# A change to a kernel

A Trainium2 kernel in raw Bass. Each change is traced through the code before it is run; then its result is given, and at the end why.

## The inputs

From the reference program:

~~~python
D_MODEL = 1024
BATCH = 1
SEQ = 1024
DEPTH = 1
DEC_BATCH = 8
DEC_SEQ = 4
PAST_LEN = 512
PAGE_SIZE = 128
HEAD_DIM = 64
A_HEADS = 8
A_WIDTH = A_HEADS * HEAD_DIM
CHUNK = 128
B_HEADS = 8
B_KV_HEADS = 4
B_WIDTH = B_HEADS * HEAD_DIM
KV_WIDTH = B_KV_HEADS * HEAD_DIM
MIX_WIDTH = A_WIDTH + B_WIDTH
IDX_HEADS = 4
IDX_DIM = 64
TOPK_MAX = 256
Q_BLOCK = 128
ROPE_THETA = 500000.0
ROT_DIM = HEAD_DIM // 4
ATTN_SCALE = HEAD_DIM ** -0.5
N_GROUPS = 4
EXPERTS_PER_GROUP = 8
N_EXPERTS = N_GROUPS * EXPERTS_PER_GROUP
TOP_K_EXPERTS = 2
D_EXPERT = 512
DEEPNORM_ALPHA = (2.0 * DEPTH) ** 0.25
DEEPNORM_BETA = (8.0 * DEPTH) ** -0.25
LN_EPS = 1e-5
S_AU = A_WIDTH
S_AV = S_AU + A_WIDTH
S_Q = S_AV + B_WIDTH
S_K = S_Q + KV_WIDTH
S_V = S_K + KV_WIDTH
S_QI = S_V + IDX_HEADS * IDX_DIM
S_KI = S_QI + IDX_DIM
IN_WIDTH = S_KI + IDX_HEADS
IN_SPLITS = (S_AU, S_AV, S_Q, S_K, S_V, S_QI, S_KI)
kernel_name = 'hymba_gmlp_dsa_hmoe_step'
~~~

The reference program's inputs, by name, type and shape:

~~~text
x_prompt: float32 [1, 1024, 1024]
x_sample: float32 [8, 4, 1024]
cache_k: float32 [1, 40, 128, 4, 64]
cache_v: float32 [1, 40, 128, 4, 64]
cache_kidx: float32 [1, 40, 128, 64]
page_table: int32 [8, 4]
c_prompt: float32 [1, 1024]
c_sample: float32 [8, 1024]
w_ada: float32 [1, 1024, 6144]
b_ada: float32 [1, 6144]
w_in: float32 [1, 1024, 2372]
a_ln_g: float32 [1, 8, 64]
a_ln_b: float32 [1, 8, 64]
w_spatial: float32 [1, 8, 128, 128]
b_spatial: float32 [1, 8, 128]
w_out: float32 [1, 1024, 1024]
ln1_g: float32 [1, 1024]
ln1_b: float32 [1, 1024]
w_group_router: float32 [1, 1024, 4]
w_expert_router: float32 [1, 1024, 4, 8]
w_gate: float32 [1, 32, 1024, 512]
w_up: float32 [1, 32, 1024, 512]
w_down: float32 [1, 32, 512, 1024]
ln2_g: float32 [1, 1024]
ln2_b: float32 [1, 1024]
~~~

## The kernel

This version passes the check below. Parts that the changes do not touch are left out, as marked.

~~~python
from contextlib import ExitStack
import numpy as np
import concourse.bass as bass
from concourse import mybir
F32 = mybir.dt.float32
I32 = mybir.dt.int32
U32 = mybir.dt.uint32
ALU = mybir.AluOpType
ACT = mybir.ActivationFunctionType
AX = mybir.AxisListType.X
P = 128
D = 1024
DC = D // P
SEQ = 1024
SEQS, DSEQ = 8, 4
NS = SEQS * DSEQ
TILES = SEQ // P
TOK = SEQ + NS
HD = 64
AH = 8
QH, KVH, IH = 8, 4, 4
PAST, PAGE = 512, 128
NPG = PAST // PAGE
# ... lines 24 to 26 left out
NG, EPG = 4, 8
NE = NG * EPG
# ... lines 29 to 32 left out
NEG_INADM = -3.0e38
# ... lines 34 to 37 left out
MAXEXTRA = (2 * TOK) // CAP
SLOTS = NE + MAXEXTRA
GROUPS = [("av", 512), ("au", 0), ("kv", 1536), ("q", 1024)]
IDX_AT, IDX_W = 2048, 4 * HD + HD + IH
SEARCH = 32
# ... lines 43 to 45 left out
def rows(t):
    return P if t < TILES else NS
# ... lines 48 to 92 left out
def step_kernel(nc, a, outs):
# ... lines 94 to 110 left out
    with ExitStack() as keep, ExitStack() as tail:
        def sb(ctx, name, shape, dt=F32):
            return ctx.enter_context(nc.sbuf_tensor(name, shape, dt))
        def sem(ctx, name):
            return ctx.enter_context(nc.semaphore(name))
        psum = keep.enter_context(nc.psum_tensor("psum", [P, 8 * 512], F32))
        bank = [psum[:, 512 * i:512 * (i + 1)] for i in range(8)]
        const = sb(keep, "const", list(table.shape))
        def c(name, r=P):
            n, w = at[name]
            return const[0:r, n:n + w]
        logit = sb(keep, "logit", [P, TILES + 1, NG + NE])
# ... lines 123 to 127 left out
        q_s = sb(tail, "q_s", [NS, QH * HD])
# ... lines 129 to 135 left out
        def at_room(name, offset, shape, dt=F32):
            return nc.alloc_sbuf_tensor_at(name, shape, dt, offset=room_at + offset)
        KB = 1024
# ... lines 139 to 192 left out
        pages = tail.enter_context(ExitStack())
        pt = sb(pages, "pt", [1, SEQS * NPG], I32)
        top = sb(pages, "top", [P, 8])
        st = sb(pages, "st", [P, 2, 4])
        cbuf = at_room("cbuf", 0, [P, 5 * (PAST + DSEQ) + 2 * PAST])
        zero = at_room("zero", 14464, [P, D])
# ... lines 199 to 205 stand in the diff
        d_w = [sem(pages, f"d_w{i}") for i in range(2)]
        d_rw = sem(pages, "d_rw")
        w_o = at_room("w_o", W0, [P, DC, D])
        rw = at_room("rw", S0 + 40 * KB, [P, DC, NG + NE])
# ... lines 210 to 213 left out
        with ExitStack() as ctx:
# ... lines 215 to 250 left out
            s_adamm2 = stage_sem("s_adamm2")
# ... lines 252 to 296 left out
            queue = [("try", 0, i) for i in range(SEARCH)] + [("end", 0, 0)]
            queue += [("pick", t, i) for t in range(2, TILES) for i in range(PICK)]
            began, time = False, 0.0
            for x in LATE:
                ORDER.append(x)
# ... lines 302 to 309 stand in the diff
            def ahead(p):
# ... lines 311 to 355 left out
            with nc.Block() as block:
                @block.sync
                def _(sp):
# ... lines 359 to 380 left out
                    for t in range(2, TILES + 1):
                        sp.wait_ge(s_trf, tr_done(("h", t - 2, 1)))
                        sp.dma_start(x_nat[0:rows(t), t % 2, :], x_tile[t]).then_inc(s_x[t % 2], 16)
# ... lines 384 to 391 left out
                    for t in (TILES - 1, TILES):
                        sp.wait_ge(s_roti, t + 1)
                        sp.dma_start(new_kidx[t], idx_nat[0:rows(t), t % 3, 256:320]).then_inc(s_sti[t % 3], 16)
# ... lines 395 to 404 left out
                    sp.dma_start(pt[:, :], a["page_table"].rearrange("b n -> (b n)").unsqueeze(0)).then_inc(c_pt, 16)
# ... lines 406 to 434 left out
                def _(pool):
                    g = nc.gpsimd
                    count = [0]
                    def then(ins):
                        count[0] += 1
                        ins.then_inc(poolc, 1)
                        pool.wait_ge(poolc, count[0])
# ... lines 442 to 475 left out
                    for t in range(TILES + 1):
# ... lines 477 to 481 left out
                        if t == 1:
                            pool.wait_ge(s_const, 16)
                            pool.wait_ge(s_sp, 16 * (2 + 2 * SEQS))
                            g.tensor_tensor(wsp[:, :, :], wsp[:, :, :], c("tril").unsqueeze(1).to_broadcast([P, AH, P]), ALU.mult).then_inc(s_tril, 1)
# ... lines 486 to 492 left out
                    for n, t in enumerate(TURN):
# ... lines 494 to 498 left out
                        bc = lambda y: y.unsqueeze(2).to_broadcast([r, AH, HD])
# ... lines 500 to 515 left out
                        rotate(k_nat[0:r, n % 2, :].rearrange("p (n d) -> p n d", d=HD), t, r, (KVH,)).then_inc(s_rotk, 1)
                        pool.wait_ge(s_rotk, n + 1)
                        pool.wait_ge(s_ev, EVN[(t, 3)])
                        if t < TILES:
                            rotate(q_tile(t).rearrange("p c (n d) -> p c n d", d=HD), t, r, (4, 2)).then_inc(s_rotq, 1)
                        else:
# ... lines 522 to 527 stand in the diff
                        n = TRN[key]
                        if n >= 2:
                            pe.wait_ge(s_tre[n % 2], n // 2)
                        for col, src in parts:
                            r, w = src.shape[0], src.shape[-1]
                            last = nc.tensor.transpose(bank[n % 2][0:w, col:col + r], src, c("ident", r)[:, 0:r])
# ... lines 534 to 543 left out
                            last = nc.tensor.transpose(bank[BTB[n % 3]][:, col:col + P], src, c("ident"))
# ... lines 545 to 558 left out
                    for kind, t, i in ORDER:
# ... lines 560 to 643 left out
                        elif kind == "ada":
# ... lines 645 to 651 left out
                            last.then_inc(s_adamm2, 1)
# ... lines 653 to 882 left out
                def _(dve):
                    v = nc.vector
                    count = [0]
                    def then(ins):
                        count[0] += 1
                        ins.then_inc(dvec, 1)
                        dve.wait_ge(dvec, count[0])
# ... lines 890 to 953 left out
                    for kind, t, i in ORDER:
                        if kind == "h":
# ... lines 956 to 962 left out
                            else:
                                for j in range(2):
                                    n = TRN[("h", t, j)]
                                    dst = mixT[:, 4 * j:4 * j + 4, SEQ:SEQ + NS].rearrange("p k (s i) -> p k s i", i=DSEQ)
                                    src = bank[n % 2].rearrange("p (k r) -> p k r", k=4)[:, :, 0:NS].rearrange("p k (s i) -> p k s i", i=DSEQ)
# ... lines 968 to 971 left out
                                    v.tensor_tensor(dst, dst, shift, ALU.add).then_inc(s_tre[n % 2], 1)
# ... lines 973 to 994 left out
                        elif kind == "ada" and t % DC == DC - 1:
# ... lines 996 to 998 left out
                            dve.wait_ge(s_adamm2, t + 1)
# ... lines 1000 to 1037 left out
                        elif kind == "pv" and i == 1:
                            q = t
                            t, j, _ = pair(2 * q)
# ... lines 1041 to 1046 left out
        W = P + 16
# ... lines 1048 to 1051 left out
        pnT = cbuf[0:NS, p0 + 2 * NS:p0 + 2 * NS + 2 * W].rearrange("p (j n) -> p j n", j=2)
        prT = cbuf[:, p0 + 2 * NS + 2 * W:p0 + 2 * NS + 2 * W + 2 * NPG * W].rearrange("p (j k n) -> p j k n", j=2, k=NPG)
        c_pad, c_nmx, c_exp, c_pn, c_trp, c_trpe, c_o, c_oe, c_ot, c_out = (
# ... lines 1055 to 1061 stand in the diff
            kipT = at_room("kipT", C0 + 8 * KB, [HD, 4, PAST])
            kpT = at_room("kpT", C0 + 16 * KB, [P, 4, 2, PAST])
# ... lines 1064 to 1070 stand in the diff
            c_qk = sem(ctx, "c_qk")
# ... lines 1072 to 1079 left out
            with nc.Block() as block:
                @block.sync
                def _(sp):
                    for i in range(2):
                        cut = slice(i * 512, (i + 1) * 512)
                        sp.dma_start(w_o[:, 0:4, cut], a["w_out"][0, 0:4 * P, cut].rearrange("(c p) n -> p c n", p=P)).then_inc(d_w[i], 16)
                        for j in range(2):
                            for b in range(2):
                                r0 = 512 + 256 * j + 128 * b
                                sp.dma_start(w_o[64 * b:64 * b + 64, 4 + 2 * j:6 + 2 * j, cut],
                                             a["w_out"][0, r0:r0 + 128, cut].rearrange("(i d) n -> d i n", i=2)).then_inc(d_w[i], 16)
                    sp.dma_start(rw[:, :, 0:NG], a["w_group_router"][0].rearrange("(c p) g -> p c g", p=P)).then_inc(d_rw, 16)
                    sp.dma_start(rw[:, :, NG:NG + NE], a["w_expert_router"][0].rearrange("(c p) g e -> p c (g e)", p=P)).then_inc(d_rw, 16)
                    sp.wait_ge(b_fill, 16 * MAXEXTRA)
# ... lines 1094 to 1105 stand in the diff
                def _(pe):
                    def fill(key, parts):
# ... lines 1108 to 1110 left out
                        for i, src in enumerate(parts):
                            r, m = src.shape
                            last = nc.tensor.transpose(bank[n % 2][0:m, i * r:(i + 1) * r], src, c("ident", r)[:, 0:r])
                        last.then_inc(c_trf, 1)
# ... lines 1115 to 1120 left out
                    def scores(half):
                        f = dict(start=(half == 0), stop=(half == 1))
                        lists = [("ki", 0, isel, bank[2], bank[3])] + [("k", j, qsel[:, j, :, :], bank[4 + j], bank[6 + j]) for j in range(2)]
                        for kind, j, sel, out, out_new in lists:
                            pe.wait_ge(c_tre, CTRN[(kind, SEQ_OF(half, 3), j)] + 1)
                            for g in range(4):
                                s = SEQ_OF(half, g)
                                new = slice(SEQ + s * DSEQ, SEQ + (s + 1) * DSEQ)
                                mine = slice(32 * g, 32 * g + 32)
# ... lines 1130 to 1132 left out
                    pe.wait_ge(c_qz, 3)
                    fill(("q", 0, 0), [qzs[:, h, :] for h in range(QH)])
                    nc.tensor.matmul(bank[3][:, P:P + IH], c("spread", NS), w_i[0:NS, TILES, :], start=True, stop=True).then_inc(c_wr, 1)
                    for i in range(2):
                        pe.wait_ge(c_pg[i], 16 * SEQS * NPG)
# ... lines 1138 to 1148 left out
                def _(act):
                    s_ = nc.scalar
                    def empty(key, dst, src):
                        n = CTRN[key]
                        act.wait_ge(c_trf, n + 1)
                        s_.activation(dst, src(bank[n % 2]), ACT.Copy).then_inc(c_tre, 1)
# ... lines 1155 to 1170 left out
                def _(dve):
                    v = nc.vector
                    count = [0]
                    def then(ins):
                        count[0] += 1
                        ins.then_inc(c_dve, 1)
                        dve.wait_ge(c_dve, count[0])
# ... lines 1178 to 1180 left out
                    for e in range(2):
                        dst = isel[:, :, :].rearrange("p (s e) n -> p e s n", e=2)[:, e, :, 16 * e:16 * e + 16]
                        v.tensor_copy(dst.rearrange("p s (h w) -> p s h w", w=DSEQ), by_seq(qi_s[:, :, :])[:, e]).then_inc(c_sel, 1)
                    then(v.memset(qsel[:, :, :, :], 0.0))
                    dve.wait_ge(c_tre, 1)
                    for j in range(2):
                        for e in range(2):
                            dst = qsel[:, j, :, :].rearrange("p (s e) n -> p e s n", e=2)[:, e, :, 16 * e:16 * e + 16]
                            v.tensor_copy(dst.rearrange("p s (h w) -> p s h w", w=DSEQ), by_seq(qzsT[:, 4 * j:4 * j + 4, :])[:, e]).then_inc(c_sel, 1)
                    dve.wait_ge(c_wr, 1)
                    dve.wait_ge(c_trf, 1)
                    v.tensor_tensor(wsel[:, :], bank[3][:, P:P + IH], c("head"), ALU.mult).then_inc(c_sel, 1)
                    dve.wait_ge(c_sel, 7)
                    v.tensor_reduce(wrow[:, :], wsel[:, :], AX, ALU.add).then_inc(c_sel, 1)
# ... lines 1195 to 1201 left out
        TA = TILES + 1
        def at_route(name, offset, shape):
            return nc.alloc_sbuf_tensor_at(name, shape, F32, offset=route_at + offset)
        with ExitStack() as ctx:
# ... lines 1206 to 1208 left out
            h2T = at_room("h2T", S0 + 24 * KB, [P, DC, P])
# ... lines 1210 to 1212 left out
            vec["scale2"] = nc.alloc_sbuf_tensor_at("scale2", [P, D], F32, offset=bias_base + 8 * KB)
# ... lines 1214 to 1220 stand in the diff
            ex = at_route("ex", 3744, [P, TA])
            ei = at_route("ei", 3808, [P, 2, TA])
            gsum, gw, pw = (at_route(n, 3904 + 64 * i, [P, TA]) for i, n in enumerate(("gsum", "gw", "pw")))
            ohg, gpri, el, pri = (at_route(n, 4096 + 32 * i, [P, EPG]) for i, n in enumerate(("ohg", "gpri", "el", "pri")))
            oh = [at_route(f"oh{k}", 4224 + 32 * k, [P, EPG]) for k in range(2)]
            msum = at_route("msum", 4288, [P, TA, NE])
            prod = at_route("prod", 5440, [P, NE])
            gmax, pm, m1, m2 = (at_route(n, 5568 + 32 * i, [P, 1]) for i, n in enumerate(("gmax", "pm", "m1", "m2")))
# ... lines 1229 to 1245 left out
            d_trf = sem(ctx, "d_trf")
# ... lines 1247 to 1255 stand in the diff
            def x1_of(t, r, b):
                return mixT[:, :, t * P:(t + 1) * P] if t < TILES else wide(z[0:r, b, :])
# ... lines 1258 to 1263 stand in the diff
                    for i in range(2):
                        sp.dma_start(xr[:, i, :], x_tile[DT[i]]).then_inc(d_x[i], 16)
# ... lines 1266 to 1270 left out
                    for n, t in enumerate(DT):
# ... lines 1272 to 1282 left out
                        if n + 2 < TA:
                            sp.dma_start(xr[0:rows(DT[n + 2]), n % 2, :], x_tile[DT[n + 2]]).then_inc(d_x[n % 2], 16)
# ... lines 1285 to 1288 left out
                    sp.wait_ge(d_st[1], 16 * 4)
# ... lines 1290 to 1296 stand in the diff
                            if n >= 1:
                                pe.wait_ge(d_tre, 2 * n - 1 + j)
                            for k in range(4):
# ... lines 1300 to 1327 stand in the diff
                        pe.wait_ge(c_pad, 2)
                        pe.wait_ge(c_pg[2], 16 * SEQS * NPG)
                        for j in range(2):
                            for half in range(2):
                                for k in range(NPG + 1):
# ... lines 1333 to 1341 left out
                    for n, t in enumerate(DT):
# ... lines 1343 to 1353 left out
                        else:
                            for half in range(2):
# ... lines 1356 to 1366 stand in the diff
                            pe.wait_ge(c_oe, 1)
# ... lines 1368 to 1373 stand in the diff
                            prob_transposes(1)
                        if n == 5:
                            prob_values()
                        if n == NSAMP:
                            for half in range(2):
# ... lines 1379 to 1403 stand in the diff
                                act.wait_ge(d_lg, n)
# ... lines 1405 to 1420 stand in the diff
                        if n == 5:
                            act.wait_ge(c_ot, 1)
                            for j in range(2):
                                for b in range(2):
                                    own = slice(b * HD, (b + 1) * HD)
                                    src = bank[7][own, 2 * j * P:2 * (j + 1) * P].rearrange("p (s w) -> p s w", w=32)[:, :, 8 * b:8 * b + 8]
                                    nc.scalar.activation(mixT[own, 4 + 2 * j:6 + 2 * j, SEQ:SEQ + NS].rearrange("p i (s w) -> p i s w", w=DSEQ),
                                                         src.rearrange("p s (i w) -> p i s w", i=2), ACT.Copy).then_inc(c_out, 1)
# ... lines 1429 to 1435 stand in the diff
                    pool.wait_ge(d_v, 16 * 5)
                    g.tensor_tensor(h2[:, 1, :], vec["ln1_b"][:, :], vec["scale2"][:, :], ALU.mult).then_inc(d_gs, 1)
                    pool.wait_ge(d_gs, 1)
                    g.tensor_tensor(vec["shift2"][:, :], vec["shift2"][:, :], h2[:, 1, :], ALU.add).then_inc(d_gs, 1)
                    g.tensor_tensor(vec["scale2"][:, :], vec["scale2"][:, :], vec["ln1_g"][:, :], ALU.mult).then_inc(d_gs, 1)
                    for n, t in enumerate(DT):
                        r, b = rows(t), n % 2
                        pool.wait_ge(d_mv, n + 1)
                        g.tensor_scalar(mv[0:r, b, 1:2], mv[0:r, b, 1:2], EPS, None, ALU.add).then_inc(d_pool, 1)
                        pool.wait_ge(d_pool, 2 * n + 1)
                        g.tensor_tensor(mv[0:r, b, 1:2], mv[0:r, b, 1:2], c("minushalf", r)[:, 0:1], ALU.pow).then_inc(d_rs, 1)
                        if n == TA - 1:
                            continue
                        pool.wait_ge(d_h2, n + 1)
                        x1t = x1_of(t, r, b)
                        g.tensor_tensor(x1t, wide(z[0:r, b, :]), wide(vec["ln1_g"][0:r, :]), ALU.mult).then_inc(d_pool, 1)
                        pool.wait_ge(d_pool, 2 * n + 2)
                        g.tensor_tensor(x1t, x1t, wide(vec["ln1_b"][0:r, :]), ALU.add).then_inc(d_x1, 1)
                @block.vector
                def _(dve):
                    v = nc.vector
                    count = [0]
                    def then(ins):
                        count[0] += 1
                        ins.then_inc(d_dve, 1)
                        dve.wait_ge(d_dve, count[0])
# ... lines 1462 to 1468 left out
                    def mask_scores():
                        then(v.tensor_scalar(sc, sc, NEG_TAKEN, NEG_MASK, ALU.not_equal, ALU.mult))
                        for j in range(2):
                            then(v.tensor_tensor(pr[:, j, :], pr[:, j, :], sc, ALU.add))
                            then(v.tensor_reduce(st[:, j, 0:1], pr[:, j, :], AX, ALU.max))
                            v.tensor_scalar(st[:, j, 1:2], st[:, j, 0:1], -HD ** -0.5, None, ALU.mult).then_inc(c_nmx, 1)
                    def normalise():
                        for j in range(2):
                            dve.wait_ge(c_exp, j + 1)
                            then(v.reciprocal(st[:, j, 3:4], st[:, j, 2:3]))
                            then(v.tensor_scalar(pr[:, j, :], pr[:, j, :], st[:, j, 3:4], None, ALU.mult))
# ... lines 1480 to 1514 stand in the diff
                    select(0, 9)
                    dve.wait_ge(d_v, 16 * 5)
                    for n, t in enumerate(DT):
                        r, b = rows(t), n % 2
# ... lines 1519 to 1550 left out
                        if n == TA - 1:
# ... lines 1552 to 1561 stand in the diff
        weight = sb(keep, "weight", [P, 2, TILES + 1])
        slot = sb(keep, "slot", [P, 2, TILES + 1], I32)
        tokens = sb(keep, "tokens", [P, SLOTS + 1], I32)
# ... lines 1565 to 1580 left out
        with ExitStack() as ctx:
# ... lines 1582 to 1588 left out
            tile_of = sb(ctx, "tile_of", [P, 2, TA])
# ... lines 1590 to 1592 left out
            onetile = sb(ctx, "onetile", [P, 2 * TA, SLOTS + 1])
            below = sb(ctx, "below", [1, MAXEXTRA, NE])
# ... lines 1595 to 1602 stand in the diff
            with nc.Block() as block:
                @block.sync
                def _(sp):
                    for e in range(2):
                        for w, view, n in ((wg, wg_v, "g"), (wu, wu_v, "u"), (wd, wd_v, "d")):
                            sp.dma_start(w[:, e, :, :], view[e]).then_inc(f_w[n][e], 16)
                @block.vector
                def _(dve):
                    v = nc.vector
                    count = [0]
                    def then(ins):
                        count[0] += 1
                        ins.then_inc(e_dve, 1)
                        dve.wait_ge(e_dve, count[0])
                    def bc(x, *shape):
                        return x.to_broadcast(list(shape))
# ... lines 1619 to 1624 stand in the diff
                    total = bank[3][:, 0:NE]
                    then(v.tensor_tensor(over[:, :, :], bc(total.unsqueeze(2), P, NE, NSTEP), bc(c("steps").unsqueeze(1), P, NE, NSTEP), ALU.is_gt))
                    then(v.tensor_reduce(extra[:, :], over[:, :, :], AX, ALU.add))
                    then(v.tensor_tensor_scan(incl[:, :], c("ones")[:, 0:NE], extra[:, :], 0.0, ALU.mult, ALU.add))
                    then(v.scalar_tensor_tensor(out=ebase[:, :], in0=incl[:, :], scalar=float(NE - 1), in1=extra[:, :], op0=ALU.add, op1=ALU.subtract))
                    rank = bank[2][:, 0:TA * NE].rearrange("p (t e) -> p t e", e=NE)
                    picked(rr[:, :, :], bc(rank.unsqueeze(1), P, 2, TA, NE))
                    picked(eb[:, :, :], bc(ebase[:, :].unsqueeze(1).unsqueeze(1), P, 2, TA, NE))
                    limits = c("steps").unsqueeze(1).unsqueeze(1)
                    then(v.tensor_tensor(ge[:, :, :, :], bc(rr[:, :, :].unsqueeze(3), P, 2, TA, NSTEP), bc(limits, P, 2, TA, NSTEP), ALU.is_ge))
                    then(v.tensor_reduce(jj[:, :, :], ge[:, :, :, :], AX, ALU.add))
                    then(v.scalar_tensor_tensor(out=pos_of[:, :, :], in0=jj[:, :, :], scalar=-float(CAP), in1=rr[:, :, :], op0=ALU.mult, op1=ALU.add))
                    then(v.tensor_tensor(eb[:, :, :], eb[:, :, :], jj[:, :, :], ALU.add))
# ... lines 1638 to 1647 stand in the diff
                    then(v.tensor_tensor(below[:, :, :], bc(incl[0:1, :].unsqueeze(1), 1, MAXEXTRA, NE),
                                         bc(c("iota", 1)[:, 0:MAXEXTRA].unsqueeze(2), 1, MAXEXTRA, NE), ALU.is_le))
                    then(v.tensor_reduce(exf[:, 0:MAXEXTRA], below[:, :, :], AX, ALU.add))
                    then(v.tensor_scalar(exf[:, 0:MAXEXTRA], exf[:, 0:MAXEXTRA], float(NE - 1), None, ALU.min))
                    then(v.tensor_copy(exf[:, MAXEXTRA:MAXEXTRA + 1], incl[0:1, NE - 1:NE]))
# ... lines 1653 to 1678 stand in the diff
            REST, HALVES, QUARTERS = CAP - UNIT, P // UNIT, P // (CAP - UNIT)
            xg = sb(ctx, "xg", [CAP, 2, D])
            xgT = sb(ctx, "xgT", [P, 2, DC, CAP])
# ... lines 1682 to 1735 left out
                    last = nc.tensor.transpose(bank[1 if k < 4 else 7][:, (k % 4) * CAP:(k % 4 + 1) * CAP], x[:, k, :], c("ident", CAP)[:, 0:CAP])
# ... lines 1737 to 1751 left out
            with nc.Block() as block:
                @block.sync
                def _(sp):
# ... lines 1755 to 1759 left out
                    with sp.Fori(0, (NE - 2) // 2) as i:
                        for b in range(2):
                            e = 2 * i + b
                            for n, w, used in (("g", wg, f_g2), ("u", wu, f_g2), ("d", wd, f_d2)):
                                src = {"g": wg_v, "u": wu_v, "d": wd_v}[n][bass.ds(e + 2, 1), :, :, :].rearrange("e p k n -> p (e k) n")
                                sp.wait_ge(used, e + 1)
                                sp.dma_start(w[:, b, :, :], src).then_inc(f_w[n][b], 16)
# ... lines 1767 to 1778 left out
                def _(pool):
                    n_extra = count_extras(pool)
                    for e in range(NE + 1):
                        if e >= 2:
                            pool.wait_ge(f_tx, e - 1)
                        nc.gpsimd.indirect_dma_start(out=xg[:, e % 2, :], out_offset=None, in_=h2_dram[:, :],
                                                     in_offset=bass.IndirectOffsetOnAxis(ap=tokens[0:CAP, e:e + 1].bitcast(U32), axis=0)).then_inc(f_x[e % 2], 16)
                    for i in range(1, MAXEXTRA + 1):
                        with pool.If(n_extra > i - 1):
                            pool.wait_ge(f_tx, NE + i - 1)
                            nc.gpsimd.indirect_dma_start(out=xg[:, i % 2, :], out_offset=None, in_=h2_dram[:, :],
                                                         in_offset=bass.IndirectOffsetOnAxis(ap=tokens[0:CAP, NE + i:NE + i + 1].bitcast(U32), axis=0)).then_inc(f_x[i % 2], 16)
                @block.tensor
                def _(pe):
# ... lines 1793 to 1795 left out
                    def expert(e, b, half):
# ... lines 1797 to 1810 left out
                            last = nc.tensor.transpose(bank[0][:, m * P:(m + 1) * P], hid1[:, m * P:(m + 1) * P], c("ident"))
# ... lines 1812 to 1817 left out
                        nc.tensor.transpose(bank[6][:, 0:P], hid2[:, :], c("ident")).then_inc(f_t2, 1)
# ... lines 1819 to 1830 left out
                def _(act):
                    s = nc.scalar
                    def x_part(e, b):
                        act.wait_ge(f_tx, e + 1)
                        s.activation(xgT[:, b, 0:4, :], bank[1][:, 0:4 * CAP], ACT.Copy).then_inc(f_xa, 1)
# ... lines 1836 to 1891 left out
                    def then(ins):
                        done[0] += 1
                        ins.then_inc(f_wt, 1)
                        dve.wait_ge(f_wt, done[0])
# ... lines 1896 to 1903 left out
                            v.tensor_scalar(diag[:, k, t, :], c("ident"), weight[:, k, t:t + 1], None, ALU.mult).then_inc(g_diag, 1)
# ... lines 1905 to 1952 left out
                def _(sp):
                    for t in range(TA):
                        r = rows(t)
                        sp.wait_ge(g_out, t + 1)
                        sp.dma_start(y_tile[t], yo[0:r, t % 4, :]).then_inc(g_st[t % 4], 16)
                    for i in range(4):
                        sp.wait_ge(g_st[i], 16 * len(range(i, TA, 4)))
                @block.gpsimd
                def _(pool):
                    g = nc.gpsimd
                    def gather(t):
                        r = rows(t)
                        if t >= 4:
                            pool.wait_ge(g_f, t - 3)
                        for k, y in enumerate((y1, y2)):
                            g.indirect_dma_start(out=y[0:r, t % 4, :], out_offset=None, in_=ys_dram[:, :],
                                                 in_offset=bass.IndirectOffsetOnAxis(ap=slot[0:r, k, t:t + 1].bitcast(U32), axis=0)).then_inc(g_y[t % 4], 16)
                    for t in range(4):
                        gather(t)
                    for t in range(TA):
                        r, m = rows(t), rstd[0:rows(t), t % 3, :]
                        if t + 4 < TA:
                            gather(t + 4)
                        pool.wait_ge(g_sq, t + 1)
                        g.tensor_scalar(m, m, 1.0 / D, EPS, ALU.mult, ALU.add).then_inc(g_eps, 1)
                        pool.wait_ge(g_eps, t + 1)
                        g.tensor_tensor(m, m, c("minushalf", r)[:, 0:1], ALU.pow).then_inc(g_rs, 1)
                @block.tensor
                def _(pe):
                    pe.wait_ge(g_diag, 2 * TA)
                    for t in range(TA):
                        r = rows(t)
                        pe.wait_ge(g_y[t % 4], 32 * (t // 4 + 1))
                        if t >= 4:
                            pe.wait_ge(g_gated, t - 3)
                        for k, y in enumerate((y1, y2)):
                            for half in range(2):
                                last = nc.tensor.matmul(bank[2 * (t % 4) + half][0:r, :], diag[0:r, k, t, 0:r], y[0:r, t % 4, half * 512:(half + 1) * 512],
                                                        start=(k == 0), stop=(k == 1))
                        last.then_inc(g_f, 1)
                @block.scalar
                def _(act):
                    for t in range(TA):
                        r, x, m = rows(t), x1_of(t), nmean[0:rows(t), t % 3, :]
                        act.wait_ge(g_res, t + 1)
                        if t >= 3:
                            act.wait_ge(g_out, t - 2)
                        nc.scalar.activation(wide(dev[0:r, 0, :]), x, ACT.Copy, accum_out=m).then_inc(g_sum, 1)
                        act.wait_ge(g_sum, t + 1)
                        nc.scalar.activation(m, m, ACT.Copy, scale=-1.0 / D).then_inc(g_mean, 1)
                        act.wait_ge(g_mean, t + 1)
                        if t >= 1:
                            act.wait_ge(g_sq, t)
                        nc.scalar.activation(wide(dev[0:r, 1, :]), x, ACT.Square, bias=m, accum_out=rstd[0:r, t % 3, :]).then_inc(g_sq, 1)
# ... lines 2007 to 2056 left out
~~~

## The check

Each version is built for the chip and then run in the instruction-level simulator with its race detector on. The run must end, and the outputs must be finite and agree with the reference within bounds. A version can fail by a data race, a semaphore race, a deadlock, NaN or inf, wrong values, a read of memory that it has not written, or a refusal by the build. The simulator fills memory that was never written with NaN and refuses most reads of bytes that still belong to an earlier tile.

## Change 1, to the kernel above

~~~diff
--- before.py
+++ after.py
@@ -199,7 +199,9 @@
         k_pg = at_room("k_pg", S0, [P, SEQS * NPG, KVH * HD])
         ki_pg = at_room("ki_pg", S0 + 32 * KB, [P, SEQS * NPG, HD])
         v_pg = at_room("v_pg", W0 + 32 * KB, [P, SEQS * NPG, KVH * HD])
+        qzs = at_room("qzs", 4 * KB, [NS, QH, P])
         b_zero = sem(pages, "b_zero")
+        c_qz = sem(pages, "c_qz")
         b_fill = sem(pages, "b_fill")
         c_pt = sem(pages, "c_pt")
         c_pg = [sem(pages, f"c_pg{i}") for i in range(3)]
@@ -302,8 +304,8 @@
                 began = began or x[0] == "ready"
                 if began:
                     time += COST.get(x[0], 0.0)
-                while queue and time >= (4.0 if queue[0][0] == "try" else 1.3):
-                    time -= 4.0 if queue[0][0] == "try" else 1.3
+                while queue and time >= (5.5 if queue[0][0] == "try" else 1.3):
+                    time -= 5.5 if queue[0][0] == "try" else 1.3
                     ORDER.append(queue.pop(0))
             ORDER += queue + [("mix", TILES - 1, 0), ("kpost", TILES - 1, 0), ("aT", TILES - 2, 0)]
             NA = len(ORDER)
@@ -522,6 +524,13 @@
                             rotate(q_s[:, :].rearrange("p (n d) -> p n d", d=HD), t, r, (QH,)).then_inc(s_rotq, 1)
                         pool.wait_ge(s_rotq, n + 1)
                     gate(TILES)
+                    pool.wait_ge(s_adamm2, 2 * DC)
+                    g.memset(qzs[:, :, :], 0.0).then_inc(c_qz, 1)
+                    pool.wait_ge(c_qz, 1)
+                    dst = qzs[:, :, :].rearrange("p (j b i) w -> p j b i w", j=2, b=2)
+                    src = q_s[:, :].rearrange("p (j b i w) -> p j b i w", j=2, b=2, i=2)
+                    for b in range(2):
+                        g.tensor_copy(dst[:, :, b, :, b * HD:(b + 1) * HD], src[:, :, b, :, :]).then_inc(c_qz, 1)
                 @block.tensor
                 def _(pe):
                     def fill(key, parts):
@@ -1055,7 +1064,6 @@
             sem(pages, n) for n in ("c_pad", "c_nmx", "c_exp", "c_pn", "c_trp", "c_trpe", "c_o", "c_oe", "c_ot", "c_out"))
         with ExitStack() as ctx:
             C0 = W0 + 32 * KB
-            qzs = at_room("qzs", C0, [NS, QH, P])
             qzsT = at_room("qzsT", C0 + 4 * KB, [P, QH, NS])
             qsel = at_room("qsel", C0 + 5 * KB, [P, 2, SEQS, NS])
             isel = at_room("isel", C0 + 7 * KB, [HD, SEQS, NS])
@@ -1064,7 +1072,6 @@
             relw = at_room("relw", C0, [P, L])
             wsel = at_room("wsel", C0 + 2080, [P, IH])
             wrow = at_room("wrow", C0 + 2112, [P, 1])
-            c_qz = sem(ctx, "c_qz")
             c_sel = sem(ctx, "c_sel")
             c_trf = sem(ctx, "c_trf")
             c_tre = sem(ctx, "c_tre")
@@ -1094,12 +1101,7 @@
                 @block.gpsimd
                 def _(pool):
                     g = nc.gpsimd
-                    g.memset(qzs[:, :, :], 0.0).then_inc(c_qz, 1)
-                    pool.wait_ge(c_qz, 1)
-                    dst = qzs[:, :, :].rearrange("p (j b i) w -> p j b i w", j=2, b=2)
-                    src = q_s[:, :].rearrange("p (j b i w) -> p j b i w", j=2, b=2, i=2)
-                    for b in range(2):
-                        g.tensor_copy(dst[:, :, b, :, b * HD:(b + 1) * HD], src[:, :, b, :, :]).then_inc(c_qz, 1)
+                    pool.wait_ge(c_trf, 1)
                     g.memset(prT[:, :, :, P:W], 0.0).then_inc(c_pad, 1)
                     g.memset(pnT[:, :, P:W], 0.0).then_inc(c_pad, 1)
                 @block.tensor
@@ -1214,7 +1216,6 @@
             vec.update({n: nc.alloc_sbuf_tensor_at(n, [P, D], F32, offset=bias_base + 4 * i * KB) for i, n in enumerate(("ln1_g", "ln1_b"))})
             vec_s = {n: nc.alloc_sbuf_tensor_at(n + "_s", [NS, D], F32, offset=kT_base + 4 * i * KB)
                      for i, n in enumerate(("gate1", "shift2", "scale2"))}
-            lgT = at_room("lgT", 12288, [NG + NE, P])
             mk = at_route("mk", 0, [P, 2, TA, NE])
             cum = at_route("cum", 2304, [P, TA + 1, NE])
             gs = at_route("gs", 3584, [P, TA, NG])
@@ -1247,9 +1248,6 @@
             d_tre = sem(ctx, "d_tre")
             d_lg = sem(ctx, "d_lg")
             d_lge = sem(ctx, "d_lge")
-            d_lt = sem(ctx, "d_lt")
-            d_lte = sem(ctx, "d_lte")
-            back = slice(3 * P, 3 * P + NG + NE)
             d_sx = sem(ctx, "d_sx")
             def wide(y):
                 return y.rearrange("p (c n) -> p c n", n=P)
@@ -1258,6 +1256,34 @@
             h2_tile = [h2_dram[t * P:t * P + rows(t), :] for t in range(TA)]
             DT = list(range(TILES - 1)) + [TILES, TILES - 1]
             NSAMP = TILES - 1
+            def one_hot(v, then, dst, x, top, n, scratch):
+                then(v.scalar_tensor_tensor(out=scratch, in0=x, scalar=top, in1=c("first")[:, 0:n], op0=ALU.is_equal, op1=ALU.mult))
+                then(v.tensor_reduce(pm[:, :], scratch, AX, ALU.max))
+                then(v.tensor_scalar(dst, scratch, pm[:, 0:1], None, ALU.is_equal))
+            def route(v, then, m):
+                t = DT[m]
+                G, E = logit[:, t, 0:NG], logit[:, t, NG:NG + NE].rearrange("p (g e) -> p g e", g=NG)
+                then(v.tensor_reduce(gmax[:, :], G, AX, ALU.max))
+                then(v.tensor_scalar(gs[:, t, :], G, gmax[:, 0:1], None, ALU.subtract))
+                one_hot(v, then, ohg[:, 0:NG], G, gmax[:, 0:1], NG, gpri[:, 0:NG])
+                picked = prod[:, :].rearrange("p (g e) -> p g e", g=NG)
+                of_group = ohg[:, 0:NG].unsqueeze(2).to_broadcast([P, NG, EPG])
+                then(v.tensor_tensor(picked, E, of_group, ALU.mult))
+                then(v.tensor_reduce(el[:, :], picked.rearrange("p g e -> p e g"), AX, ALU.add))
+                then(v.tensor_reduce(m1[:, :], el[:, :], AX, ALU.max))
+                one_hot(v, then, oh[0][:, :], el[:, :], m1[:, 0:1], EPG, pri[:, :])
+                then(v.scalar_tensor_tensor(out=el[:, :], in0=oh[0][:, :], scalar=NEG_INADM, in1=el[:, :], op0=ALU.mult, op1=ALU.add))
+                then(v.tensor_reduce(m2[:, :], el[:, :], AX, ALU.max))
+                one_hot(v, then, oh[1][:, :], el[:, :], m2[:, 0:1], EPG, pri[:, :])
+                then(v.tensor_tensor(ex[:, t:t + 1], m2[:, :], m1[:, :], ALU.subtract))
+                for k in range(2):
+                    mine = mk[:, k, t, :].rearrange("p (g e) -> p g e", g=NG)
+                    then(v.tensor_tensor(mine, oh[k][:, :].unsqueeze(1).to_broadcast([P, NG, EPG]), of_group, ALU.mult))
+                    if t == TILES:
+                        then(v.tensor_scalar(mk[:, k, t, :], mk[:, k, t, :], c("valid")[:, t:t + 1], None, ALU.mult))
+                then(v.tensor_tensor(msum[:, t, :], mk[:, 0, t, :], mk[:, 1, t, :], ALU.add))
+                after = DT[m + 1] if m + 1 < TA else TA
+                return v.tensor_tensor(cum[:, after, :], cum[:, t, :], msum[:, t, :], ALU.add)
             with nc.Block() as block:
                 @block.sync
                 def _(sp):
@@ -1290,7 +1316,7 @@
                     sp.wait_ge(d_sx, 16)
                 @block.tensor
                 def _(pe):
-                    def logits(n):
+                    def turn(n):
                         r = rows(DT[n])
                         pe.wait_ge(d_h2, n + 1)
                         for j in range(2):
@@ -1300,28 +1326,24 @@
                                 last = nc.tensor.transpose(bank[j][:, k * P:k * P + r], h2[0:r, n % 2, (4 * j + k) * P:(4 * j + k + 1) * P],
                                                            c("ident", r)[:, 0:r])
                             last.then_inc(d_trf, 1)
+                    def logits(n):
+                        r = rows(DT[n])
                         pe.wait_ge(d_tre, 2 * n + 2)
                         pe.wait_ge(d_rw, 32)
                         if n >= 1:
-                            pe.wait_ge(d_lte, n)
-                        if n == 3:
-                            pe.wait_ge(c_trpe, 2)
+                            pe.wait_ge(d_lge, n)
+                        if n in (3, 4):
+                            pe.wait_ge(c_trpe, 2 * (n - 2))
                         for k in range(DC):
-                            last = nc.tensor.matmul(bank[6][0:NG + NE, 0:r], rw[:, k, :], h2T[:, k, 0:r], start=(k == 0), stop=(k == DC - 1))
+                            last = nc.tensor.matmul(bank[6][0:r, 0:NG + NE], h2T[:, k, 0:r], rw[:, k, :], start=(k == 0), stop=(k == DC - 1))
                         last.then_inc(d_lg, 1)
-                    def turn_back(n):
-                        r = rows(DT[n])
-                        pe.wait_ge(d_lge, n + 1)
-                        if n == 3:
-                            pe.wait_ge(c_trpe, 4)
-                        nc.tensor.transpose(bank[6][0:r, back], lgT[:, 0:r], c("ident", NG + NE)[:, 0:NG + NE]).then_inc(d_lt, 1)
                     def prob_transposes(j):
                         pe.wait_ge(c_pn, j + 1)
                         if j == 1:
                             pe.wait_ge(c_trpe, 2)
                         for k in range(NPG):
                             nc.tensor.transpose(bank[7][:, k * P:(k + 1) * P], pr[:, j, k * P:(k + 1) * P], c("ident"))
-                        pe.wait_ge(*((d_lte, 3) if j == 0 else (d_lge, 4)))
+                        pe.wait_ge(d_lge, 3 + j)
                         nc.tensor.transpose(bank[6][0:NS, (1 + j) * P:(2 + j) * P], pn[:, j, :], c("ident")).then_inc(c_trp, 1)
                     def prob_values():
                         pe.wait_ge(c_trpe, 4)
@@ -1356,11 +1378,11 @@
                                 if n == 0:
                                     pe.wait_ge(d_w[half], 16 * 5)
                                 for k in range(DC):
+                                    if n >= 1 and half == 1 and k == DC - 2:
+                                        turn(n - 1)
                                     last = nc.tensor.matmul(out[half], mixT[:, k, t * P:(t + 1) * P], w_o[:, k, half * 512:(half + 1) * 512],
                                                             start=(k == 0), stop=(k == DC - 1))
                             last.then_inc(d_mm, 1)
-                        if n >= 2:
-                            turn_back(n - 2)
                         if n == 4:
                             prob_transposes(0)
                         if n == 6:
@@ -1368,6 +1390,8 @@
                             for q in range(4):
                                 last = nc.tensor.transpose(bank[7][:, q * P:(q + 1) * P], oN[:, q, :], c("ident"))
                             last.then_inc(c_ot, 1)
+                        if n == NSAMP:
+                            turn(n - 1)
                         if n >= 1:
                             logits(n - 1)
                         if n == 4:
@@ -1379,25 +1403,12 @@
                                 pe.wait_ge(d_parte, half + 1)
                                 last = nc.tensor.matmul(out[half][0:NS, :], c("fold"), part[:, half * 512:(half + 1) * 512], start=True, stop=True)
                             last.then_inc(d_mm, 1)
-                    turn_back(TA - 2)
+                    turn(TA - 1)
                     logits(TA - 1)
-                    turn_back(TA - 1)
                 @block.scalar
                 def _(act):
-                    def logit_rows(n):
-                        r = rows(DT[n])
-                        act.wait_ge(d_lt, n + 1)
-                        nc.scalar.activation(logit[0:r, DT[n], :], bank[6][0:r, back], ACT.Copy).then_inc(d_lte, 1)
-                    def prob_parts(j):
-                        act.wait_ge(c_trp, j + 1)
-                        nc.scalar.activation(prT[:, j, :, 0:P], bank[7].rearrange("p (k n) -> p k n", k=NPG), ACT.Copy).then_inc(c_trpe, 1)
-                        nc.scalar.activation(pnT[:, j, 0:P], bank[6][0:NS, (1 + j) * P:(2 + j) * P], ACT.Copy).then_inc(c_trpe, 1)
                     for n, t in enumerate(DT):
                         r = rows(t)
-                        if n >= 1:
-                            logit_rows(n - 1)
-                        if n == 3:
-                            prob_parts(0)
                         for j in range(2):
                             act.wait_ge(d_trf, 2 * n + j + 1)
                             if n >= 1:
@@ -1405,16 +1416,17 @@
                             nc.scalar.activation(h2T[:, 4 * j:4 * j + 4, 0:r], bank[j].rearrange("p (k r) -> p k r", k=4)[:, :, 0:r],
                                                  ACT.Copy).then_inc(d_tre, 1)
                         act.wait_ge(d_lg, n + 1)
-                        if n >= 1:
-                            act.wait_ge(d_lt, n)
-                        nc.scalar.activation(lgT[:, 0:r], bank[6][0:NG + NE, 0:r], ACT.Copy).then_inc(d_lge, 1)
+                        nc.scalar.activation(logit[0:r, t, :], bank[6][0:r, 0:NG + NE], ACT.Copy).then_inc(d_lge, 1)
                         if n == 1:
                             for j in range(2):
                                 act.wait_ge(c_nmx, j + 1)
                                 nc.scalar.activation(pr[:, j, :], pr[:, j, :], ACT.Exp, bias=st[:, j, 1:2], scale=HD ** -0.5,
                                                      accum_out=st[:, j, 2:3]).then_inc(c_exp, 1)
-                        if n == 3:
-                            prob_parts(1)
+                        if n in (2, 3):
+                            j = n - 2
+                            act.wait_ge(c_trp, j + 1)
+                            nc.scalar.activation(prT[:, j, :, 0:P], bank[7].rearrange("p (k n) -> p k n", k=NPG), ACT.Copy).then_inc(c_trpe, 1)
+                            nc.scalar.activation(pnT[:, j, 0:P], bank[6][0:NS, (1 + j) * P:(2 + j) * P], ACT.Copy).then_inc(c_trpe, 1)
                         if n == 4:
                             act.wait_ge(c_o, 1)
                             nc.scalar.activation(oN[:, :, :], bank[7].rearrange("p (q n) -> p q n", q=4), ACT.Copy).then_inc(c_oe, 1)
@@ -1429,7 +1441,6 @@
                             for half in range(2):
                                 act.wait_ge(d_part, half + 1)
                                 nc.scalar.activation(part[:, half * 512:(half + 1) * 512], bank[2 + 2 * (NSAMP % 2) + half], ACT.Copy).then_inc(d_parte, 1)
-                    logit_rows(TA - 1)
                 @block.gpsimd
                 def _(pool):
                     g = nc.gpsimd
@@ -1480,35 +1491,6 @@
                             v.tensor_tensor(pn[:, j, :].rearrange("p (s n) -> p s n", s=SEQS),
                                             pr[:, j:j + 1, PAST:L].to_broadcast([P, SEQS, DSEQ]),
                                             c("own").unsqueeze(2).to_broadcast([P, SEQS, DSEQ]), ALU.mult).then_inc(c_pn, 1)
-                    def one_hot(dst, x, top, n, scratch):
-                        then(v.scalar_tensor_tensor(out=scratch, in0=x, scalar=top, in1=c("first")[:, 0:n], op0=ALU.is_equal, op1=ALU.mult))
-                        then(v.tensor_reduce(pm[:, :], scratch, AX, ALU.max))
-                        then(v.tensor_scalar(dst, scratch, pm[:, 0:1], None, ALU.is_equal))
-                    def route(m):
-                        t = DT[m]
-                        G, E = logit[:, t, 0:NG], logit[:, t, NG:NG + NE].rearrange("p (g e) -> p g e", g=NG)
-                        dve.wait_ge(d_lte, m + 1)
-                        then(v.tensor_reduce(gmax[:, :], G, AX, ALU.max))
-                        then(v.tensor_scalar(gs[:, t, :], G, gmax[:, 0:1], None, ALU.subtract))
-                        one_hot(ohg[:, 0:NG], G, gmax[:, 0:1], NG, gpri[:, 0:NG])
-                        picked = prod[:, :].rearrange("p (g e) -> p g e", g=NG)
-                        of_group = ohg[:, 0:NG].unsqueeze(2).to_broadcast([P, NG, EPG])
-                        then(v.tensor_tensor(picked, E, of_group, ALU.mult))
-                        then(v.tensor_reduce(el[:, :], picked.rearrange("p g e -> p e g"), AX, ALU.add))
-                        then(v.tensor_reduce(m1[:, :], el[:, :], AX, ALU.max))
-                        one_hot(oh[0][:, :], el[:, :], m1[:, 0:1], EPG, pri[:, :])
-                        then(v.scalar_tensor_tensor(out=el[:, :], in0=oh[0][:, :], scalar=NEG_INADM, in1=el[:, :], op0=ALU.mult, op1=ALU.add))
-                        then(v.tensor_reduce(m2[:, :], el[:, :], AX, ALU.max))
-                        one_hot(oh[1][:, :], el[:, :], m2[:, 0:1], EPG, pri[:, :])
-                        then(v.tensor_tensor(ex[:, t:t + 1], m2[:, :], m1[:, :], ALU.subtract))
-                        for k in range(2):
-                            mine = mk[:, k, t, :].rearrange("p (g e) -> p g e", g=NG)
-                            then(v.tensor_tensor(mine, oh[k][:, :].unsqueeze(1).to_broadcast([P, NG, EPG]), of_group, ALU.mult))
-                            if t == TILES:
-                                then(v.tensor_scalar(mk[:, k, t, :], mk[:, k, t, :], c("valid")[:, t:t + 1], None, ALU.mult))
-                        then(v.tensor_tensor(msum[:, t, :], mk[:, 0, t, :], mk[:, 1, t, :], ALU.add))
-                        after = DT[m + 1] if m + 1 < TA else TA
-                        then(v.tensor_tensor(cum[:, after, :], cum[:, t, :], msum[:, t, :], ALU.add))
                     v.memset(logit[:, TILES, :], 0.0).then_inc(d_dve, 1)
                     v.memset(cum[:, DT[0], :], 0.0).then_inc(d_dve, 1)
                     count[0] += 2
@@ -1552,10 +1534,9 @@
                             x1t = x1_of(t, r, b)
                             then(v.tensor_tensor(x1t, wide(zz), wide(vec["ln1_g"][0:r, :]), ALU.mult))
                             v.tensor_tensor(x1t, x1t, wide(vec["ln1_b"][0:r, :]), ALU.add).then_inc(d_x1, 1)
-                        if n >= 2:
-                            route(n - 2)
-                    for m in (TA - 2, TA - 1):
-                        route(m)
+                        if n >= 1:
+                            dve.wait_ge(d_lge, n)
+                            then(route(v, then, n - 1))
         tail.close()
         vec2 = {n: sb(keep, "v2" + n, [P, D]) for n in ("gate2", "ln2_g", "ln2_b")}
         g_v = sem(keep, "g_v")
@@ -1595,8 +1576,8 @@
             exf = sb(ctx, "exf", [1, MAXEXTRA + 1])
             e_dve = sem(ctx, "e_dve")
             e_exp = sem(ctx, "e_exp")
+            e_m = sem(ctx, "e_m")
             e_tile = sem(ctx, "e_tile")
-            e_onet = sem(ctx, "e_onet")
             e_pre = sem(ctx, "e_pre")
             e_one = sem(ctx, "e_one")
             e_list = sem(ctx, "e_list")
@@ -1619,6 +1600,7 @@
                     def picked(dst, x):
                         then(v.tensor_tensor(prod2[:, :, :, :], mk[:, :, :, :], x, ALU.mult))
                         then(v.tensor_reduce(dst, prod2[:, :, :, :], AX, ALU.add))
+                    route(v, then, TA - 1).then_inc(e_m, 1)
                     experts = c("iota")[:, 0:NE].unsqueeze(1).unsqueeze(1)
                     picked(ei[:, :, :], bc(experts, P, 2, TA, NE))
                     dve.wait_ge(e_pre, 2)
@@ -1638,10 +1620,14 @@
                     then(v.tensor_tensor(ei[:, :, :], ei[:, :, :], eb[:, :, :], ALU.subtract))
                     then(v.scalar_tensor_tensor(out=ei[:, :, :], in0=jj[:, :, :], scalar=0.0, in1=ei[:, :, :], op0=ALU.is_equal, op1=ALU.mult))
                     v.tensor_tensor(tile_of[:, :, :], ei[:, :, :], eb[:, :, :], ALU.add).then_inc(e_tile, 1)
+                    dve.wait_ge(e_tile, 1)
+                    places = onetile[:, :, :].rearrange("p (k t) n -> p k t n", k=2)
+                    then(v.tensor_tensor(places, bc(c("iota")[:, 0:SLOTS + 1].unsqueeze(1).unsqueeze(1), P, 2, TA, SLOTS + 1),
+                                         bc(tile_of[:, :, :].unsqueeze(3), P, 2, TA, SLOTS + 1), ALU.is_equal))
+                    then(v.tensor_tensor(places, places, bc(c("token").unsqueeze(1).unsqueeze(3), P, 2, TA, SLOTS + 1), ALU.mult))
                     for k in range(2):
                         for t in range(TA):
                             v.tensor_scalar(onepos[:, k * TA + t, :], c("iota"), pos_of[:, k, t:t + 1], None, ALU.is_equal).then_inc(e_one, 1)
-                    dve.wait_ge(e_tile, 1)
                     then(v.scalar_tensor_tensor(out=slot_f[:, :, :], in0=tile_of[:, :, :], scalar=float(CAP), in1=pos_of[:, :, :],
                                                 op0=ALU.mult, op1=ALU.add))
                     then(v.tensor_copy(slot[:, :, :], slot_f[:, :, :]))
@@ -1653,26 +1639,20 @@
                     then(v.tensor_copy(exi[:, :], exf[:, :]))
                     dve.wait_ge(e_list, 1)
                     then(v.tensor_copy(tokens[:, :], bank[4][:, 0:SLOTS + 1]))
-                @block.gpsimd
-                def _(pool):
-                    pool.wait_ge(e_tile, 1)
-                    for k in range(2):
-                        for t in range(TA):
-                            nc.gpsimd.tensor_scalar(onetile[:, k * TA + t, :], c("iota")[:, 0:SLOTS + 1], tile_of[:, k, t:t + 1], c("token")[:, t:t + 1],
-                                                    ALU.is_equal, ALU.mult).then_inc(e_onet, 1)
                 @block.scalar
                 def _(act):
+                    act.wait_ge(e_m, 1)
                     nc.scalar.activation(gs[:, :, :], gs[:, :, :], ACT.Exp).then_inc(e_exp, 1)
                     nc.scalar.activation(ex[:, :], ex[:, :], ACT.Exp).then_inc(e_exp, 1)
                 @block.tensor
                 def _(pe):
+                    pe.wait_ge(e_m, 1)
                     flat = lambda y: y.rearrange("p t e -> p (t e)")
                     nc.tensor.matmul(bank[2][:, 0:TA * NE], c("before"), flat(msum[:, :, :]), start=True, stop=False)
                     nc.tensor.matmul(bank[2][:, 0:TA * NE], c("ones"), flat(cum[:, 0:TA, :]), start=False, stop=True).then_inc(e_pre, 1)
                     nc.tensor.matmul(bank[3][:, 0:NE], c("ones"), cum[:, TA, :], start=True, stop=True).then_inc(e_pre, 1)
                     for n in range(2 * TA):
                         pe.wait_ge(e_one, n + 1)
-                        pe.wait_ge(e_onet, n + 1)
                         last = nc.tensor.matmul(bank[4][:, 0:SLOTS + 1], onepos[:, n, :], onetile[:, n, :], start=(n == 0), stop=(n == 2 * TA - 1))
                     last.then_inc(e_list, 1)
         with ExitStack() as ctx:
~~~

### Trace

1. Hunks, in order.
 - qzs moves from C0 to room +4 KB, and c_qz moves to `pages`.
 - The schedule cost of "try" goes from 4.0 to 5.5.
 - The zero-fill and copies of qzs move to the end of the first block's Pool stream, behind `s_adamm2`.
 - The second block's Pool stream keeps only the pad memsets, behind `c_trf`.
 - lgT, d_lt and d_lte go. Logits come out with tokens on partitions, in `bank[6][0:r, 0:36]`.
 - `turn` is split from `logits` and placed inside the matmul stream.
 - ACT evacuates straight to logit. Its probability copies move to n = 2, 3.
 - `route` takes v and then, and lags by one tile. route(8) moves to the next block and increments e_m.
 - onetile moves from Pool to DVE, and e_onet goes.

2. qzs bytes. QH*P*4 = 4096, so the buffer is room 4096..8191. cbuf is (5*516+1024)*4 = 14416 bytes from 0, so qzs lies inside it, clear of zero at 14464. Does anything in cbuf overwrite qzs before PE reads it? The pad memsets now follow `pool.wait_ge(c_trf, 1)`, and the first c_trf increment is on the last of the eight q transposes. Score results come from matmuls that PE issues later, and matmuls complete in program order. Other writers in lines 1155-1201 are left out.

3. The qzs source. Pool rotates q_s at t == TILES and then runs `pool.wait_ge(s_rotq, n + 1)`, so the rotation has landed. The memset is waited with c_qz 1 and the two copies bring it to 3, which is PE's `pe.wait_ge(c_qz, 3)`. The semaphore lives in `pages`, which spans both blocks. The first block's tenant of room 4..8 KB is not printed. The wait for 16 fits `last.then_inc(s_adamm2, 1)`, one increment per ada item, and DVE waits on the same semaphore at t + 1. In the first block PE shows no wait on this Pool tail.

4. The cost 5.5. It only moves entries between others in ORDER, and leftovers are appended by `ORDER += queue + ...`. PE and DVE both walk ORDER. Whether some item needs a pick before it is in lines left out.

5. Coverage of `turn`. n = 1..6 issue turn(0)..turn(5) inside half 1 at k = 6. n = 7 takes the printed `if n == NSAMP: turn(n - 1)`, giving turn(6). n = 8 gives turn(7), and the tail gives turn(8). Each runs once, in order, provided the unprinted branch above `else` is the NSAMP one. The transposes write banks 0 and 1 while the open group is in banks 2 to 5, so has_written bits of that group are not cleared. `last` inside turn is local.

6. Banks 0/1 and h2T. turn(n) waits d_tre 2n-1+j, the evacuation of bank j for n-1. ACT's h2T copy keeps its printed gate under n >= 1, `act.wait_ge(d_lg, n)`. logits(n) waits d_tre 2n+2. For n = 0: d_trf 1, 2, then d_tre 2, then d_lg 1, then d_lge 1.

7. Bank 6. logits(n) waits d_lge n.
 - PE iteration 4: prob_transposes(0) waits d_lge 3 and writes columns 128..255. logits(3) waits d_lge 3 and c_trpe 2, so ACT's pnT read is over.
 - Then prob_transposes(1) waits c_trpe 2 and d_lge 4.
 - logits(4) waits c_trpe 4.
 No PE write meets an ACT read there. logits(3) with start clears bits but not data.
 Bank 7: c_trpe 2, c_trpe 4 and c_oe guard its successive writers.

8. Deadlock around n = 4. ACT n = 2 evacuates logits(2), then waits c_trp 1. PE iteration 4 runs turn(3) first, needing d_tre 5 and 6 (ACT n = 2, before that wait) and d_h2 4. It then needs c_pn 1 from normalise. Could normalise sit behind route(3), which needs d_lge 4 and so logits(3)? The earlier code already needed c_pn before PE iteration 5 gave DVE its next d_mm, so normalise is no later than DVE iteration 4. Route is the last statement of the loop body, after it. ACT n = 1 needs c_nmx, and DVE route(1) needs only d_lge 2, incremented before that wait. No cycle.

9. Later iterations. PE 5: logits(4) needs c_trpe 4 from ACT n = 3, whose c_trp 2 came in iteration 4. Then prob_values gives c_o for ACT n = 4. PE 6: turn(5) needs d_tre 9 and 10 (ACT n = 4, before its c_o wait), then c_oe. PE 7: d_part is issued before turn(6), and the folded matmul finishes d_mm 8 afterwards. PE 8: turn(7) needs d_h2 8, which needs d_mm 8, already issued. DVE n = 8 route(7) waits d_lge 8, from logits(7) in PE 8. All are met.

10. h2 reuse. h2(n+2) must follow turn(n). DVE iteration n+1 ends with route(n) behind d_lge n+1, which is after those transposes, so the chain holds even without unseen waits.

11. New logits operands. Stationary is h2T[:, k, 0:r], 128 x r; moving is rw, 128 x 36; output is r x 36. ACT writes logit[0:r]. For the sample tile the other rows keep DVE's zeros, as the memset requires.

12. route(8) in the next block. Its scratch ends at 5568+3*32+4 in the route area, where mk, cum and msum already survive `tail.close()`. logit is in `keep`. The old wait on d_lte 9 is gone, and nobody waits d_lge 9. What orders ACT's last write before DVE's read? Only the end of nc.Block. Before the change the kernel handed other data between blocks that way, such as DVE's msum and cum to PE, though those were completion-waited on DVE. The Trainium skill does not state what a block's end drains. This stays a risk, not a shown fault.

13. e_m. route returns the cum[:, 9] add, which increments e_m; gs, ex and msum were waited before it. ACT and PE both wait e_m 1. DVE's `picked` reads mk, already waited. In the loop, cum goes 8 -> 7 through DT, and `then(route(...))` waits the final add of each route; 7 -> 9 is route(8)'s add in the next block.

14. onetile. Both operations have shape [P, 2, 9, SLOTS+1], three free dims as in prod2's operations. tile_of is waited with e_tile 1. token becomes [P, 1, 9, 1]. Equality times token gives the former value. Both are waited before any e_one increment, so `pe.wait_ge(e_one, n + 1)` covers onetile as well.

15. Weighing. No printed line gives a race, a cycle or a bad value. The riskiest new accesses are qzs inside cbuf, closed by `pool.wait_ge(c_trf, 1)`, and DVE's read of the last logit rows, which rests on the block boundary. The room tenant at 4 KB and the 5.5 schedule remain unseen. The forecast is a pass, with a race as the main alternative.

Verdict before the run: it passes the check (chance of passing: 77 in 100).

### Result

The version passed the check. It also gave the right result on a Trainium2 chip.

## Why change 1 passed

A near version failed with a data race:

~~~text
RaceCondition: Single-core race (core 0)
WRITE(cbuf_83) without proper synchronization with prior op READ(qzs_88) which is PE instruction #1381, but this WRITE is only synchronized with PE instructions through #1375.
Prior Instruction I-4844 :  PE Matmult out=[dt.float32@psum_set+160:[[4096, 128], [1, 32]]] in=[dt.float32@const_set:[[1340, 32], [1, 32]], dt.float32@qzs_88_set+640:[[1024, 32], [1, 128]]] start_tensor_calc=True stop_tensor_calc=True is_transpose=True tile_size=(32, 128) tile_position=(0, 0) 
Current Instruction I-4835 :  PL Memset out=[dt.float32@cbuf_83_set+1740:[[3604, 32], [144, 2], [1, 16]]] mode=Const constant=0  update:S[c_pad]++1
~~~

From that version to this one:

~~~diff
--- before.py
+++ after.py
@@ -1102,4 +1102,5 @@
                 def _(pool):
                     g = nc.gpsimd
+                    pool.wait_ge(c_trf, 1)
                     g.memset(prT[:, :, :, P:W], 0.0).then_inc(c_pad, 1)
                     g.memset(pnT[:, :, P:W], 0.0).then_inc(c_pad, 1)
~~~

The weakest place is `qzs`, now at room bytes 4096 to 8191, inside `cbuf`, whose row is 3604 elements or 14416 bytes. PE still has to read it in the second block, in `fill(("q", 0, 0), [qzs[:, h, :] for h in range(QH)])`, and Pool clears pads of `cbuf` in the same block.

The message gives the overlap. The `pnT` pad memset starts at `cbuf` element 1740, byte 6960 of the room. The transpose #1381 reads `qzs` from element 640, head 5, which is room bytes 6656 to 7167. The pad's first run, 6960 to 7023, lies inside it. Without the added line, Pool was ordered with PE only through #1375, so the memset could zero part of the queries before they were transposed.

From the same numbers, `prT` starts at element 1900, and its first pad is at room bytes 8112 to 8175, inside head 7. That overlap also needs the order, so the wait must stand before both memsets.

`pool.wait_ge(c_trf, 1)` gives it. The code puts the first `c_trf` increment on the last of the eight transposes. The skill's TensorE page states that matmuls complete in program order, so one increment covers all eight. No cycle arises: the printed wait before these transposes is `pe.wait_ge(c_qz, 3)`, which the first block's Pool stream has supplied, and the pass covers the left-out lines of `fill`.

The trace in hindsight. The forecast was right. Step 2 decided it, with step 15 naming `pool.wait_ge(c_trf, 1)` as the closing line: `qzs` lies inside `cbuf` and the pad memsets follow the eight transposes. It did not compute the pad addresses; the message supplies element 1740. Steps 2, 3, 4 and 5 leaned in part on left-out lines: other `cbuf` writers, the first block's tenant at 4 KB, the pick order and the NSAMP branch. The pass settles these for the checker, and also step 12's doubt about the last `logit` rows across the block boundary. The chip gave the right result in its run.

To carry over. When a buffer is moved under another view's bytes, compute the byte range of each small write to that view, pads included, and find the wait that puts each after the last read of the moved buffer. One increment on the last transpose is enough where the readers are TensorE transposes, since they complete in order.
